# A change to a kernel

A Trainium2 kernel in raw Bass. Each change is traced through the code before it is run; then its result is given, and at the end why.

## The inputs

From the reference program:

~~~python
D_MODEL = 1024
BATCH = 1
SEQ = 512
DEPTH = 2
CHUNK = 64
N_MIXERS = 2
EPS = 1e-6
RET_HEADS = 4
RET_QK_DIM = D_MODEL // RET_HEADS
RET_V_DIM = 2 * D_MODEL // RET_HEADS
RET_QK_WIDTH = RET_HEADS * RET_QK_DIM
RET_WIDTH = RET_HEADS * RET_V_DIM
ROPE_BASE = 10000.0
ATT_HEADS = 16
ATT_HEAD_DIM = 2 * D_MODEL // ATT_HEADS
ATT_WIDTH = ATT_HEADS * ATT_HEAD_DIM
LEFT_CHUNKS = 8
BAND = (LEFT_CHUNKS + 1) * CHUNK
MAX_REL = 2 * CHUNK
N_RET_LAYERS = (DEPTH + 1) // 2
N_ATT_LAYERS = DEPTH // 2
DEPTH_2 = 1
D_MIX = 1024
GDN_HEADS = 4
GDN_HEAD_DIM = 128
GDN_WIDTH = 512
GDN_CONV = 4
GDN_CHUNK = 64
DSA_HEADS = 4
DSA_HEAD_DIM = 64
DSA_WIDTH = 256
DSA_Q_RANK = 256
DSA_KV_RANK = 128
IDX_HEADS = 4
IDX_DIM = 64
DSA_TOPK_MAX = 256
Q_BLOCK = 128
CONV_CH = 256
CONV_WIDTH = 31
MEM_LEN = 256
XA_HEADS = 4
XA_HEAD_DIM = 128
XA_WIDTH = 512
D_FF = 4 * D_MODEL
N_IN = 3 * GDN_WIDTH + GDN_WIDTH + 2 * GDN_HEADS + DSA_Q_RANK + DSA_KV_RANK + IDX_DIM + IDX_HEADS + 2 * CONV_CH
def setup_inputs(seed=0):
    out = dict(first_inputs(seed))
    for name, value in second_inputs(seed + 1).items():
        if name != "x":
            out[name + "_2"] = value
    return out
def setup_inputs(seed=0):
    import zlib
    import numpy as np
    out = dict(_drawn_inputs(seed))
    spreads = {}
    factors = {'att_q_g': 6.611,
     'att_k_g': 7.118,
     'norm_mix_2': 3.734,
     'gdn_norm_2': 8.0,
     'dsa_q_norm_2': 8.0,
     'dsa_k_norm_2': 8.0,
     'conv_dw_b_2': 6.028,
     'conv_ln_g_2': 28.724,
     'conv_ln_b_2': 22.474,
     'norm_mem_2': 8.0,
     'norm_cross_2': 8.0,
     'xa_q_norm_2': 8.0,
     'xa_k_norm_2': 8.0,
     'norm_mlp_2': 12.751}
    for name, (base, spread) in spreads.items():
        noise = np.random.default_rng([zlib.crc32(name.encode()), seed]).standard_normal(out[name].shape)
        drawn = base * np.exp(spread * noise) if base else spread * noise
        out[name] = __import__('jax').numpy.asarray(drawn.astype(out[name].dtype))
    for name, factor in factors.items():
        out[name] = (out[name] * factor).astype(out[name].dtype)
    return out
~~~

## The kernel

This version passes the check below. Parts that the changes do not touch are left out, as marked.

~~~python
from contextlib import ExitStack
import numpy as np
import concourse.bass as bass
from concourse import mybir
ALU = mybir.AluOpType
ACT = mybir.ActivationFunctionType
AX = mybir.AxisListType
F32 = mybir.dt.float32
F32R = mybir.dt.float32r
I32 = mybir.dt.int32
P = 128
D = 1024
S = 512
KT = D // P
NT = S // P
# ... lines 16 to 24 left out
MEM = 256
XH, XD = 4, 128
# ... lines 27 to 37 left out
PI_BELOW = 3.1415925
FINAL = 'mlp_out1'
DIRECT_2 = ['mem_2', 'w_in_2', 'dsa_w_qb_2', 'dsa_w_qi_2', 'dsa_w_kvb_2', 'w_out_2', 'xa_wq_2', 'xa_wkv_2', 'xa_wo_2', 'mlp_w1_2', 'mlp_w2_2']
REGION = 108 * 1024
# ... lines 42 to 48 stand in the diff
    ("c", KT), ("norm_g0", KT), ("norm_g1", KT), ("ada_b0", 3 * KT), ("ada_b1", 3 * KT),
    ("ret_gn_g", 2 * KT), ("att_q_g", 1), ("att_k_g", 1), ("norm_mix", KT), ("norm_mem", KT),
    ("norm_cross", KT), ("norm_mlp", KT), ("gdn_conv", 12 * GDN_TAPS), ("gdn_a_log", GH),
    ("gdn_dt_bias", GH), ("gdn_norm", 1), ("dsa_q_norm", 1), ("dsa_k_norm", 1),
# ... lines 53 to 62 left out
CONST = {"ident": (0, P), "causal": (P, P), "cumsum": (2 * P, P), "halves": (3 * P, 2)}
NCONST = 3 * P + 2
class Steps:
# ... lines 66 to 68 left out
    def done(self, name=None):
        self.count += 1
        if name is not None:
            self.marks[name] = (self.count, self.loop)
        return self.sem, 1
# ... lines 74 to 80 left out
    def at(self, name, i=None):
        value, loop = self.known.get(name, (1, None))
        if loop is None:
            return self.sem, value
        per, start, first = self.known["loop " + loop]
        return self.sem, (i - first) * per + value
# ... lines 87 to 91 left out
    def after(self, name, turns):
        value, loop = self.known.get(name, (1, None))
        per, start, first = self.known.get("loop " + str(loop), (0, 0, 0))
        return self.sem, (turns - 1) * per + value
def build(nc, ins, out, known):
    ctx = ExitStack()
    with ctx:
# ... lines 99 to 108 left out
        sq = sb("sq", [P, 2, S])
# ... lines 110 to 114 left out
        xT = sb("xT", [P, KT, S])
# ... lines 116 to 126 left out
        ident = const[:, 0:P]
# ... lines 128 to 133 left out
        acc = [ctx.enter_context(nc.psum_tensor(f"acc{b}", [P, S], F32)) for b in range(2)]
        sc = [ctx.enter_context(nc.psum_tensor(f"sc{b}", [P, S], F32)) for b in range(2)]
        ob = [ctx.enter_context(nc.psum_tensor(f"ob{b}", [P, S], F32)) for b in range(2)]
# ... lines 137 to 141 left out
        unit_used = sem("unit_used")
# ... lines 143 to 151 left out
        PE = Steps(sem("tensor_steps"), known.get("PE", {}))
        AC = Steps(sem("scalar_steps"), known.get("AC", {}))
        V = Steps(sem("vector_steps"), known.get("V", {}))
# ... lines 155 to 159 left out
        def at(name, shape, offset, dt=F32):
            size = 4
            for n in shape[1:]:
                size *= n
            assert offset + size <= REGION, (name, offset + size)
            return nc.alloc_sbuf_tensor_at(name, shape, dt, offset=region + offset)
# ... lines 166 to 168 left out
        W = 64 * KB
# ... lines 170 to 172 left out
        x_tok = at("x_tok", [P, NT, D], W)
# ... lines 174 to 247 left out
        mh = at("mem_high", [P, KT, MEM], 48 * KB, F32R)
        ml = at("mem_low", [P, KT, MEM], 56 * KB, F32R)
        mn = at("mem_normed", [P, KT, MEM], 56 * KB)
        xq = at("xa_q", [P, XH, S], 64 * KB)
        xk = at("xa_k", [P, XH, MEM], 72 * KB)
# ... lines 253 to 257 left out
        fscale = at("mlp_scale", [P, S], W + 16 * KB)
# ... lines 259 to 287 left out
        U = {}
# ... lines 289 to 295 left out
        def product(e, bank, u, c, rhs_high, rhs_low, start=True, stop=True, k1=KT, inputs=None, late=None, hook=None):
            s = c % RING
            e.wait_ge(split_done, u + 1)
            for k in range(k1):
                if inputs is not None:
                    e.wait_ge(*V.at(f"{inputs}h{k}"))
                if late is not None and late[0] == k:
                    e.wait_ge(*late[1])
                e.matmul(bank[:, :], wh[:, s, k, :], rhs_high(k), start=(start and k == 0), stop=False)
                e.matmul(bank[:, :], wh[:, s, k, :], rhs_low(k), start=False, stop=False)
                last = e.matmul(bank[:, :], wl[:, s, k, :], rhs_high(k), start=False,
                                stop=(stop and k == k1 - 1))
                if k == k1 - 1:
                    last.then_inc(unit_used, 1)
                if hook is not None:
                    hook(k)
        def feat(e, bank, u, c, inputs=None):
            product(e, bank, u, c, lambda k: hh[:, k, :], lambda k: hl[:, k, :], inputs=inputs)
        def pair(e, u, c, inputs=None, free=None, high=None, low=None, hooks={}):
            high, low = (hh, hl) if high is None else (high, low)
            order = [(0, 0), (0, 1)]
            for k in range(KT):
                order += [(1, k)] + ([(0, k + 2)] if k + 2 < KT else [])
            for n, (b, k) in enumerate(order):
                s = (c + b) % RING
                if n in hooks:
                    hooks[n]()
                if k == 0:
                    e.wait_ge(split_done, u + b + 1)
                    if free is not None:
                        e.wait_ge(*free[b])
                if b == 0 and inputs is not None:
                    e.wait_ge(*V.at(f"{inputs}h{k}"))
                e.matmul(acc[b][:, :], wh[:, s, k, :], high[:, k, :], start=(k == 0), stop=False)
                e.matmul(acc[b][:, :], wh[:, s, k, :], low[:, k, :], start=False, stop=False)
                last = e.matmul(acc[b][:, :], wl[:, s, k, :], high[:, k, :], start=False, stop=(k == KT - 1))
                if k == KT - 1:
                    last.then_inc(unit_used, 1)
        def tok(e, u, c, tag, free, lh=hh, ll=hl, tiles=NT, between=None, banks=acc):
            s = c % RING
            assert s % 2 == 0
            e.wait_ge(split_done, u + 2)
            for t in range(tiles):
                if t % 2 == 0:
                    e.wait_ge(*free[t // 2])
                o = banks[t // 2][:, (t % 2) * 256:(t % 2 + 1) * 256].rearrange("p (a n) -> p a n", a=2)
                for k in range(KT):
                    h, l = lh[:, k, t * P:(t + 1) * P], ll[:, k, t * P:(t + 1) * P]
                    e.matmul(o, h, wh[:, s:s + 2, k, :], start=(k == 0), stop=False)
                    e.matmul(o, h, wl[:, s:s + 2, k, :], start=False, stop=False)
                    last = e.matmul(o, l, wh[:, s:s + 2, k, :], start=False, stop=(k == KT - 1))
                if t == tiles - 1:
                    last.then_inc(unit_used, 2)
                elif t % 2 == 1:
                    last.then_inc(*PE.done(tag))
                if between is not None and t in between:
                    between[t]()
        def columns(e, x, c0, start, stop, name=None, n=NT, parts=P, of=None):
            for t in range(n):
                last = e.matmul(st[:, c0 + t:c0 + t + 1], x[:, t * P:(t + 1) * P],
                                (ones if of is None else of)[0:parts, 0:1],
                                start=(start is True or (start == "first" and t == 0)),
                                stop=(stop is True or (stop == "last" and t == n - 1)))
            if name is not None:
                last.then_inc(*PE.done(name))
        def step(e, ins, steps, name=None):
            ins.then_inc(*steps.done(name))
            e.wait_ge(*steps.last())
# ... lines 364 to 376 left out
        def spread(e, name, n=NT, c0=0, bank=None):
            for t in range(n):
                last = e.transpose((bc if bank is None else bank)[:, t * P:(t + 1) * P],
                                   rs[:, 0, c0 + t:c0 + t + 1].to_broadcast([P, P]), ident)
            last.then_inc(*PE.done(name))
        def squares(e, tag, ready, xin=None, n=S):
            for k in range(KT):
# ... lines 384 to 386 left out
                e.activation(sq[:, k % 2, 0:n], (xT if xin is None else xin)[:, k, :], ACT.Square)\
                 .then_inc(*AC.done(f"{tag}sq{k}"))
        def square_sums(e, tag, nt=NT):
            for k in range(KT):
                e.wait_ge(*AC.at(f"{tag}sq{k}"))
                columns(e, sq[:, k % 2, :], 0, "first" if k == 0 else False,
                        "last" if k == KT - 1 else False, f"{tag}cols{k}", n=nt)
        def stream_sums(e, tag, ready):
            e.wait_ge(*ready)
            columns(e, dg, 0, "first", "last", f"{tag}cols{KT - 1}")
# ... lines 397 to 402 left out
        def norm_vector(e, tag, g, bias=None, xin=None, normed=None, hhi=None, hlo=None, n=S):
            xin, normed, hhi, hlo = (xT, hn, hh, hl) if xin is None else (xin, normed, hhi, hlo)
# ... lines 405 to 429 left out
        def out_squares(e, tag, turns, tiles, before=None):
            with e.Fori(0, turns) as i:
# ... lines 432 to 434 left out
                for b in range(tiles):
                    e.wait_ge(*V.at(f"{tag}x{b}", i))
                    e.activation(sq[:, b % 2, :].unsqueeze(1), xT[:, bass.ds(i * tiles + b, 1), :], ACT.Square)\
# ... lines 438 to 443 left out
        def flat_high(e, tag, name, j, g):
            e.wait_ge(*V.at(f"{name}x{j}"))
            e.activation(hh[:, j, :], xT[:, j, :], ACT.Copy, scale=sm(g, j, 1)).then_inc(*AC.done(f"{tag}hi{j}"))
        def flat_add(e, name, j):
            e.wait_ge(unit_used, U[name] + j + 1)
            e.tensor_tensor(xT[:, j, :], acc[j % 2][:, :], xT[:, j, :], ALU.add).then_inc(*V.done(f"{name}x{j}"))
        def flat_low(e, tag, j, g):
            e.wait_ge(*AC.at(f"{tag}hi{j}"))
            e.scalar_tensor_tensor(out=hl[:, j, :], in0=xT[:, j, :], scalar=sm(g, j, 1), in1=hh[:, j, :].bitcast(F32),
                                   op0=ALU.mult, op1=ALU.subtract).then_inc(*V.done(f"{tag}h{j}"))
        def out_tensor(e, tag, free, ready, gaps=None, between=None):
            c = U[tag]
            def turn(i):
                for half in range(2):
                    for b in range(2):
                        if half == 0:
# ... lines 460 to 466 stand in the diff
                        if gaps is not None and half == 0 and isinstance(i, int) and i == 0:
                            gaps[b]()
            if between is not None:
                for i in range(KT // 2):
                    turn(i)
                return
            turn(0)
            with e.Fori(1, KT // 2) as i:
                turn(i)
        def out_vector(e, tag, gate, between=None, sums=True):
# ... lines 477 to 479 left out
            with e.Fori(0, KT // 2) as i:
                V.enter(tag, i)
                for b in range(2):
                    x = xT[:, bass.ds(i * 2 + b, 1), :]
                    p = acc[b][:, :].unsqueeze(1)
                    e.wait_ge(unit_used, c + i * 4 + b + 3)
# ... lines 486 to 509 left out
        def _(e):
# ... lines 511 to 515 left out
            for t in range(NT):
                e.dma_start(x_tok[:, t, :], ins["x"][0, t * P:(t + 1) * P, :]).then_inc(x_in[t], 16)
            def load_ada0(n):
                part, k0 = ADA_PART[n]
                for j in range(KT // 2):
                    e.dma_start(ada_w0[n][:, 2 * j:2 * j + 2, :],
                                rows(ins["ada_w"][0], 2 * j, 2 * j + 2, part * D + k0 * P, S)).then_inc(ada_in[n][j], 16)
            load_ada0(0)
            load_ada0(1)
            w = ins["ret_w_in"][0]
# ... lines 526 to 539 left out
            for k in range(KT):
                e.dma_start(ada_g0[:, k, :], ins["ada_w"][0, k * P:(k + 1) * P, 2 * D:3 * D]).then_inc(gate_in[k], 16)
# ... lines 542 to 550 left out
            load_out("ret_out", ins["ret_w_out"][0])
            w1 = ins["att_w_in"][0]
# ... lines 553 to 556 left out
            load_out("att_out", ins["att_w_out"][0])
            wm = ins["w_in_2"][0]
            for p, (name, j) in enumerate(MIX):
                u = U["mix"] + p
                if name == "small":
                    load(u, u, 0, rows(ins["w_small"], 0, KT, 0))
                else:
                    c0 = MIX_COLUMN[name] + j * P
                    load(u, u, 0, wm[:, c0:c0 + P].rearrange("(k p) n -> p k n", p=P))
            def load_flat(name, w, k1, turns):
                with e.Fori(0, turns) as i:
                    for j in range(4):
# ... lines 569 to 576 stand in the diff
                load_flat(f"mlp_in{half}", w, KT, 4)
                load_out(f"mlp_out{half}", ins["mlp_w2_2"][0], 16 * half)
            PARTS = [(0, 2), (2, 4), (4, 6), (6, 7), (7, 8)]
            for k0, k1 in PARTS:
                e.wait_ge(*AC.at(f"outc{k1 - 1}"))
                e.dma_start(out.rearrange("b (t p) d -> p (b t) d", p=P)[:, :, k0 * P:k1 * P],
                            x_tok[:, :, k0 * P:k1 * P]).then_inc(out_done, 16)
            e.wait_ge(out_done, 16 * len(PARTS))
        @block.gpsimd
        def _(e):
            def split(s, turn, k1=KT):
                u = turn * RING + s
                e.wait_ge(raw_full[s], turn * 16 + 16)
                if not isinstance(turn, int):
                    e.wait_ge(unit_used, u - RING + 1)
# ... lines 592 to 594 left out
                for k0 in range(0, k1, KT // 2):
                    low = e.tensor_tensor(wl[:, s, k0:k0 + KT // 2, :], raw[:, s, k0:k0 + KT // 2, :],
# ... lines 597 to 605 left out
            split_turns(1, U["mix"] // RING)
            def split_high(u):
                s = u % RING
                e.wait_ge(raw_full[s], u // RING * 16 + 16)
                e.wait_ge(unit_used, u - RING + 1)
                e.sem_inc(slot_free, 1)
                e.tensor_scalar(wh[:, s, :, :], raw[:, s, :, :], 1.0, 1.0, ALU.mult, ALU.mult).then_inc(high_done, 1)
            def split_low(u, half):
                s, k0 = u % RING, half * KT // 2
                e.wait_ge(high_done, u + 1)
                low = e.tensor_tensor(wl[:, s, k0:k0 + KT // 2, :], raw[:, s, k0:k0 + KT // 2, :],
# ... lines 617 to 626 left out
            for p in range(len(MIX)):
                split_high(U["mix"] + p)
                split_low(U["mix"] + p, 0)
                split_low(U["mix"] + p, 1)
                if p >= 12:
                    add_taps(p - 12)
            def every(x):
                return x.unsqueeze(1).to_broadcast([P, GH, P])
# ... lines 635 to 638 left out
            def first_inverse(t):
                e.tensor_tensor(gTT[:, t, :, :], every(ident), gM0[t // 2][:, t % 2, :, :], ALU.subtract)\
# ... lines 641 to 646 left out
            e.wait_ge(unit_used, U["mix"] + len(MIX))
            first_inverse(0)
            for n in range(SLOTS):
# ... lines 650 to 656 left out
                if 4 <= n < 16:
                    u = U["mix_out"] + (n - 4) // 3
# ... lines 659 to 662 left out
            split_turns(U["mix_out"] // RING + 1, U["xa_out"] // RING)
            split_turns(U["xa_out"] // RING, U["mlp_in0"] // RING, XH)
            split_turns(U["mlp_in0"] // RING, total_units // RING)
        @block.scalar
        def _(e):
            count_from(e, AC)
            e.dma_start(small[:, :], ins["small"]).then_inc(small_in, 16)
            e.dma_start(const[:, :], ins["const"]).then_inc(const_in, 16)
            e.dma_start(pos[:, :], ins["positions"].to_broadcast([P, S])).then_inc(pos_in, 16)
            e.wait_ge(small_in, 16)
            e.activation(cond[:, 1, :], sm("c"), ACT.Tanh, scale=0.5).then_inc(*AC.done("cond_tanh"))
            def x_out(t, half):
                n = 2 * t + half
                e.wait_ge(*PE.at(f"x{n}"))
                e.activation(xT[:, 4 * half:4 * half + 4, t * P:(t + 1) * P],
                             ob[half][:, :].rearrange("p (k n) -> p k n", k=4), ACT.Copy).then_inc(*AC.done(f"x{n}"))
            for t in range(NT):
# ... lines 680 to 682 left out
                e.activation(sq[:, :, :].rearrange("p a n -> p (a n)"), x_tok[:, t, :], ACT.Square,
# ... lines 684 to 686 left out
            e.dma_start(dec[:, :], ins["decay"][0]).then_inc(decay_in, 16)
            e.dma_start(glev[:, :, :], ins["levels"].rearrange("p (l n) -> p l n", l=LEVELS)).then_inc(levels_in, 16)
# ... lines 689 to 697 left out
            with e.Fori(0, RH) as i:
# ... lines 699 to 701 left out
                for j, dst in enumerate((q_[:, 0, :], q_[:, 1, :], k_[:, 0, :], k_[:, 1, :])):
                    e.wait_ge(unit_used, c + j + 1)
                    e.activation(dst, (acc + ob)[j][:, :], ACT.Copy).then_inc(*AC.done(f"r_qk{j}"))
                for n in range(2):
                    for b in range(2):
                        if b == 0:
                            e.wait_ge(*PE.at(f"r_v{n}", i))
                        else:
                            e.wait_ge(unit_used, c + 6 + 2 * n)
# ... lines 711 to 713 left out
                def gate(n):
                    e.wait_ge(unit_used, c + 9 + n)
# ... lines 716 to 718 left out
                for n in range(4):
# ... lines 720 to 722 left out
                    e.activation(sq[:, n % 2, :], ob[n % 2][:, :], ACT.Square).then_inc(*AC.done(f"r_sq{n}"))
# ... lines 724 to 734 left out
            e.wait_ge(*V.after("r_yl3", RH))
            e.wait_ge(decay_in, 16 * (RH + 1))
            def load_ada1(k):
                if k >= 2:
                    e.wait_ge(*V.at(f"ada1sum{k - 2}"))
                e.dma_start(ada_w1[:, k % 2, :], ins["ada_w"][1, k * P:(k + 1) * P, :]).then_inc(ada1_in[k % 2], 16)
            def ret_out_square(n):
# ... lines 742 to 744 left out
                e.activation(sq[:, n % 2, :], xT[:, n, :], ACT.Square).then_inc(*AC.done(f"ret_outsq{n}"))
# ... lines 746 to 762 left out
            def att_evict(i, t, j):
                c = U["att"] + i * 8
                dst = (aq, ak)[j // 2][:, j % 2, :]
                e.wait_ge(unit_used, c + j + 1)
                if j >= 2:
                    e.wait_ge(*PE.at(f"{t}cols{j - 2}", i))
                e.activation(sq[:, j % 2, :], acc[j % 2][:, :], ACT.Square).then_inc(*AC.done(f"{t}sq{j}"))
# ... lines 770 to 787 left out
            def att_value(i, t, b):
                c = U["att"] + i * 8
                e.wait_ge(*(PE.at(f"{t}v", i) if b == 0 else (unit_used, c + 6)))
# ... lines 791 to 794 left out
            def att_gate(i, t, h):
                e.wait_ge(unit_used, U["att"] + i * 8 + 7 + h)
# ... lines 797 to 838 left out
            for n in range(KT):
# ... lines 840 to 842 left out
                e.activation(sq[:, n % 2, :], xT[:, n, :], ACT.Square).then_inc(*AC.done(f"att_outsq{n}"))
                e.activation(ph[:, n, :], xT[:, n, :], ACT.Copy, scale=sm("norm_mix", n, 1)).then_inc(*AC.done(f"nphi{n}"))
            e.dma_start(wqb[:, :, :], ins["dsa_w_qb_2"][0].rearrange("(k p) n -> p k n", p=P)).then_inc(dsa_w_in, 16)
            e.dma_start(wqi[:, :, :], ins["dsa_w_qi_2"][0].rearrange("(k p) n -> p k n", p=P)).then_inc(dsa_w_in, 16)
# ... lines 847 to 849 left out
            def mix_evict(p):
                name, j = MIX[p]
                x = acc[p % 2]
                e.wait_ge(*(V.at(f"nms{p}") if p < 2 else (unit_used, U["mix"] + p + 1)))
# ... lines 854 to 891 left out
            def gdn_square(i):
# ... lines 893 to 895 left out
                e.activation(gsq[:, i % 2, :], gqkv[:, FEATURE[name] + h, :], ACT.Square).then_inc(*AC.done(f"g_sq{i}"))
# ... lines 897 to 913 left out
            for p in range(len(MIX)):
# ... lines 915 to 917 left out
                if p == 1:
                    for k in range(3, KT):
                        mix_high(k)
                    for a, b in ((0, 0), (DD, 0), (2 * DD, DD)):
                        e.dma_start(wkvb[:, a:a + DD], ins["dsa_w_kvb_2"][0][:, b:b + DD]).then_inc(dsa_w_in, 16)
                if p == 6:
                    e.wait_ge(*V.at("pads"))
                    for j in range(2):
# ... lines 926 to 928 left out
                        e.activation(dsq[:, j, :], ob[j][:, :], ACT.Square).then_inc(*AC.done(f"d_sq{j}"))
# ... lines 930 to 940 left out
                if p == 8:
# ... lines 942 to 944 left out
                    e.activation(dsq[:, 0, :], bc[:, :], ACT.Square).then_inc(*AC.done("d_sq2"))
# ... lines 946 to 981 left out
                if p == 11:
                    e.wait_ge(*V.at("c_centered1"))
                    for j in range(2):
                        e.activation(csq[:, j, :], co[:, j, :], ACT.Square).then_inc(*AC.done(f"c_sq{j}"))
# ... lines 986 to 1056 left out
            for t in range(NT):
# ... lines 1058 to 1062 left out
                e.activation(sq[:, t % 2, :].rearrange("p (h n) -> p h n", h=GH), heads(ob[t % 2]), ACT.Square)\
# ... lines 1064 to 1068 left out
            e.dma_start(m_tok[:, :, :], ins["mem_2"].rearrange("b (t p) d -> p (b t) d", p=P)).then_inc(mem_in, 16)
            def memory_out(k):
                e.wait_ge(*PE.at(f"m{k}"))
                e.activation(mT[:, k, :], ob[k % 2][:, 0:MEM], ACT.Copy).then_inc(*AC.done(f"m{k}"))
            e.wait_ge(mem_in, 16)
            for n in range(2):
                if n:
                    e.wait_ge(*AC.at("nkss0"))
                e.activation(msq[:, :], m_tok[:, n, :], ACT.Square, accum_out=tc[:, n, 0:1]).then_inc(*AC.done(f"nkss{n}"))
            def memory_high(k):
                e.wait_ge(*V.at(f"nkt{k}"))
                e.activation(mh[:, k, :], mn[:, k, :], ACT.Copy).then_inc(*AC.done(f"nkhi{k}"))
            for j in range(KT):
                flat_high(e, "nx", "mix_out", j, "norm_cross")
                if j >= 2:
                    e.wait_ge(*V.at(f"mix_outss{j - 2}"))
                e.activation(sq[:, j % 2, :], xT[:, j, :], ACT.Square).then_inc(*AC.done(f"mix_outsq{j}"))
                if 1 <= j <= 4:
                    memory_out(2 * j - 2)
                    memory_out(2 * j - 1)
                if 3 <= j <= 4:
# ... lines 1090 to 1101 stand in the diff
                e.wait_ge(unit_used, U["xa_q"] + 1 + h)
                e.wait_ge(*PE.at(f"x_cols{h - 2 if h >= 2 else h + 6}"))
                e.activation(sq[:, h % 2, :], acc[h % 2][:, :], ACT.Square).then_inc(*AC.done(f"x_sq{h}"))
                e.activation(xq[:, h, :], acc[h % 2][:, :], ACT.Copy, scale=qk_gain[:, 2:3]).then_inc(*AC.done(f"x_q{h}"))
            def cross_exp(h):
                e.wait_ge(*V.at(f"x_nm{h}"))
                for t in range(NT):
                    r = 4 * h + t
                    e.activation(xS[:, h, t, :], xS[:, h, t, :], ACT.Exp, bias=amax[:, 0, r:r + 1],
                                 accum_out=amax[:, 1, r:r + 1]).then_inc(*AC.done(f"x_exp{h}{t}"))
            cross_query(0)
            cross_query(1)
# ... lines 1114 to 1121 stand in the diff
                    e.activation(xP[:, h % 2, n, :], bankx[n][:, :], ACT.Copy).then_inc(*AC.done(f"x_ptc{h}{n}"))
                e.wait_ge(*PE.at(f"x_o{h}"))
                e.activation(Mh[:, h, :], ob[h % 2][:, :], ACT.Copy).then_inc(*AC.done(f"x_hi{h}"))
            for j in range(KT):
                flat_high(e, "nf", "xa_out", j, "norm_mlp")
                e.activation(fsq[:, j, :], xT[:, j, :], ACT.Square).then_inc(*AC.done(f"nfsq{j}"))
            for half in range(2):
                if half:
                    e.wait_ge(*PE.at("nfbc"))
                    e.activation(fscale[:, :], bc[:, :], ACT.Copy).then_inc(*AC.done("nfscale"))
                    e.wait_ge(unit_used, U["mlp_out0"] + 16)
                with e.Fori(0, 4) as i:
                    AC.enter(f"mlp{half}_scalar", i)
                    for j in range(4):
                        b = j % 2
                        e.wait_ge(unit_used, U[f"mlp_in{half}"] + j + 1 + i * 4)
                        e.wait_ge(*(V.at(f"f{half}yl{j + 2}", i - 1) if j < 2 else V.at(f"f{half}yl{j - 2}", i)))
                        e.activation(sq[:, b, :], acc[b][:, :], ACT.Relu).then_inc(*AC.done(f"f{half}r{j}"))
                        e.wait_ge(*V.at(f"f{half}y{j}", i))
                        e.activation(Yh[:, bass.ds(i * 4 + j, 1), :], sq[:, b, :].unsqueeze(1), ACT.Copy)\
                         .then_inc(*AC.done(f"f{half}yh{j}"))
# ... lines 1143 to 1149 stand in the diff
            count_from(e, PE)
            e.wait_ge(const_in, 16)
            for t in range(NT):
                e.wait_ge(x_in[t], 16)
                for half in range(2):
                    if t >= 1:
                        e.wait_ge(*AC.at(f"x{2 * t + half - 2}"))
                    for k in range(4):
                        last = e.transpose(ob[half][:, k * P:(k + 1) * P],
                                           x_tok[:, t, (4 * half + k) * P:(4 * half + k + 1) * P], ident)
# ... lines 1160 to 1174 left out
            with e.Fori(0, RH) as i:
                PE.enter("ret_tensor", i)
                c = U["ret"] + i * 12
                pair(e, c, U["ret"], "n0", [V.at(f"r_g{j + 2}", i - 1) for j in range(2)])
# ... lines 1179 to 1181 left out
                tok(e, c + 4, U["ret"] + 4, "r_v0", [AC.at("r_qk0", i), AC.at("r_qk1", i)])
                tok(e, c + 6, U["ret"] + 6, "r_v1", [AC.at("r_v00", i), AC.at("r_v01", i)])
# ... lines 1184 to 1195 left out
                for n in range(4):
# ... lines 1197 to 1202 left out
                    if n >= 1:
                        e.wait_ge(*AC.at(f"r_sq{n - 1}", i))
                        columns(e, sq[:, (n - 1) % 2, :], 0, "first" if n == 1 else False, False, f"r_cols{n - 1}")
# ... lines 1206 to 1208 left out
                columns(e, sq[:, 1, :], 0, False, "last", "r_cols3")
# ... lines 1210 to 1216 left out
            ready = [V.after("r_yl3", RH // 2), V.after("r_yl3", RH)]
            free = [V.after("r_g2", RH), V.after("r_g3", RH)]
# ... lines 1219 to 1224 left out
            for n in range(0, KT, 2):
                for half in range(2):
                    for b in range(2):
# ... lines 1228 to 1236 left out
                        product(e, acc[b], u, u, lambda k: Yh[:, 8 * half + k, :], lambda k: Yl[:, 8 * half + k, :],
# ... lines 1238 to 1240 left out
            columns(e, dg, 0, "first", False)
            e.wait_ge(*AC.at(f"ret_outsq{KT - 1}"))
            columns(e, sq[:, 1, :], 0, False, "last", f"n1cols{KT - 1}")
# ... lines 1244 to 1680 left out
            def mix_out_half(j, k0):
                u = U["mix_out"] + j
# ... lines 1683 to 1689 left out
                if k0 == 0:
                    last.then_inc(unit_used, 1)
# ... lines 1692 to 1700 left out
            def out_flat(name, ready, k1, between=None):
                e.wait_ge(*ready)
                for j in range(KT):
                    if j >= 2:
                        e.wait_ge(*V.at(f"{name}x{j - 2}"))
                    if name == "mix_out" and j < 2:
                        mix_out_half(j, 0)
                    else:
                        product(e, acc[j % 2], U[name] + j, U[name] + j, lambda k: Mh[:, k, :], lambda k: Ml[:, k, :], k1=k1)
                    if between is not None and j:
                        between(j - 1)
            def memory_turned(k):
# ... lines 1713 to 1716 left out
                for t in range(2):
                    last = e.transpose(ob[k % 2][:, t * P:(t + 1) * P], m_tok[:, t, k * P:(k + 1) * P], ident)
                last.then_inc(*PE.done(f"m{k}"))
            def memory_steps(j):
                if j < 4:
                    memory_turned(2 * j)
                    memory_turned(2 * j + 1)
                if j == 3:
# ... lines 1725 to 1737 stand in the diff
                last.then_inc(unit_used, 1)
# ... lines 1739 to 1750 stand in the diff
            for h in range(2):
                e.wait_ge(*AC.at(f"x_sq{h}"))
                columns(e, sq[:, h, :], 4 * h, True, True, f"x_cols{h}")
            def cross_scores(h):
                if h == 0:
                    e.wait_ge(*V.at(f"x_kn{XH - 1}"))
                for n in range(2):
                    if h:
                        e.wait_ge(*V.at(f"x_s{h - 1}{n}"))
                    for t in range(2 * n, 2 * n + 2):
                        last = e.matmul(sc[n][:, (t % 2) * MEM:(t % 2 + 1) * MEM], xq[:, h, t * P:(t + 1) * P],
                                        xk[:, h, :], start=True, stop=True)
                    last.then_inc(*PE.done(f"x_sc{h}{n}"))
            for h in range(2):
                e.wait_ge(*AC.at(f"x_q{h}"))
                feat(e, acc[h], U["xa_q"] + 2 + h, U["xa_q"] + 2 + h)
                cross_scores(h)
# ... lines 1768 to 1779 stand in the diff
                    for t in range(NT):
                        last = e.transpose(bankx[n][:, t * P:(t + 1) * P], xS[:, h, t, n * P:(n + 1) * P], ident)
                    last.then_inc(*PE.done(f"x_pt{h}{n}"))
# ... lines 1783 to 1788 left out
                last.then_inc(*PE.done(f"x_o{h}"))
            out_flat("xa_out", V.at("x_lo3"), 4)
            def turned(k):
                e.wait_ge(*V.at(f"{FINAL}x{k % 2}", k // 2))
# ... lines 1793 to 1799 stand in the diff
                    turned(2 * i - 2 + b)
                if i == KT // 2 - 1 and half == 1 and b == 1 and k == 3:
# ... lines 1802 to 1809 stand in the diff
                    for j in range(2, 4):
                        e.wait_ge(*AC.at(f"f{half}r{j - 2}", i))
                        feat(e, acc[j % 2], c + j + i * 4, c + j)
                    PE.leave(4)
# ... lines 1814 to 1820 stand in the diff
            turned(KT - 1)
        @block.vector
        def _(e):
            count_from(e, V)
# ... lines 1825 to 1854 left out
            def ada_part(n):
# ... lines 1856 to 1858 left out
                step(e, e.tensor_tensor(picked, sc[n % 2][:, :].rearrange("p (k n) -> p k n", k=4),
                                        ident.unsqueeze(1).to_broadcast([P, 4, P]), ALU.mult), V)
# ... lines 1861 to 1866 left out
            def normed(k):
                e.scalar_tensor_tensor(out=hn[:, k, :], in0=xT[:, k, :], scalar=gain[:, 0, k:k + 1], in1=bc[:, :],
# ... lines 1869 to 1892 left out
            with e.Fori(0, RH) as i:
# ... lines 1894 to 1921 left out
                def rest(n):
                    e.wait_ge(*AC.at(f"r_yh{n}", i))
                    e.tensor_tensor(Yl[:, bass.ds(i * 4 + n, 1), :], o_[n].unsqueeze(1),
# ... lines 1925 to 1945 left out
            def ret_out_add(n):
                e.wait_ge(unit_used, U["ret_out"] + n // 2 * 4 + n % 2 + 3)
# ... lines 1948 to 2057 left out
            def att_out_add(n):
                e.wait_ge(unit_used, U["att_out"] + n // 2 * 4 + n % 2 + 3)
# ... lines 2060 to 2086 left out
            def mix_scaled(p):
                e.wait_ge(*V.at("nmscale"))
                e.wait_ge(unit_used, U["mix"] + p + 1)
# ... lines 2090 to 2289 left out
            e.wait_ge(unit_used, U["mix"] + len(MIX))
# ... lines 2291 to 2419 left out
            def memory_normed(k):
                e.scalar_tensor_tensor(out=mn[:, k, :], in0=mT[:, k, :], scalar=sm("norm_mem", k, 1), in1=bc[:, 0:MEM],
                                       op0=ALU.mult, op1=ALU.mult).then_inc(*V.done(f"nkt{k}"))
            def memory_low(k):
                e.wait_ge(*AC.at(f"nkhi{k}"))
                e.tensor_tensor(ml[:, k, :], mn[:, k, :], mh[:, k, :].bitcast(F32), ALU.subtract).then_inc(*V.done(f"nkh{k}"))
            for j in range(KT):
                flat_add(e, "mix_out", j)
                flat_low(e, "nx", j, "norm_cross")
# ... lines 2429 to 2442 left out
            e.wait_ge(*PE.at("x_cols7"))
            step(e, e.tensor_scalar(rs[:, 1, 16:24], st[:, 16:24], 1.0 / XD, EPS, ALU.mult, ALU.add), V)
            roots(e, 16, 8, "xk_root")
            for h in range(XH):
                e.wait_ge(*PE.at(f"x_bc{h}"))
                e.tensor_tensor(xk[:, h, :], xk[:, h, :], (bc, ob[0], ob[1], sc[1])[h][:, 0:MEM], ALU.mult)\
                 .then_inc(*V.done(f"x_kn{h}"))
            def query_roots(n):
# ... lines 2451 to 2455 left out
                step(e, e.scalar_tensor_tensor(out=rs[:, 1, a:a + 8].rearrange("p (h t) -> p h t", h=2),
                                               in0=st[:, a:a + 8].rearrange("p (h t) -> p h t", h=2), scalar=1.0 / XD,
                                               in1=rs[:, 2, 24:24 + NT].unsqueeze(1).to_broadcast([P, 2, NT]),
                                               op0=ALU.mult, op1=ALU.add), V, f"x_qr{n}")
                roots(e, a, 8, None)
                step(e, e.tensor_scalar(rs[:, 0, a:a + 8], rs[:, 0, a:a + 8], XD ** -0.5, None, ALU.mult), V)
            def cross_softmax(h):
                for t in range(NT):
                    e.wait_ge(*PE.at(f"x_sc{h}{t // 2}"))
                    r = 4 * h + t
                    e.tensor_scalar(xS[:, h, t, :], sc[t // 2][:, (t % 2) * MEM:(t % 2 + 1) * MEM],
# ... lines 2467 to 2480 left out
            for h in range(XH):
# ... lines 2482 to 2487 left out
                if h < XH - 2:
# ... lines 2489 to 2491 left out
            cross_low(XH - 1)
            for j in range(KT):
                flat_add(e, "xa_out", j)
# ... lines 2495 to 2502 left out
            def mlp_out(half):
                c = U[f"mlp_out{half}"]
                with e.Fori(0, KT // 2) as i:
                    V.enter(f"mlp_out{half}", i)
# ... lines 2507 to 2514 stand in the diff
                    V.enter(f"mlp{half}_vector", i)
                    for j in range(4):
                        x = sq[:, j % 2, :]
# ... lines 2518 to 2521 left out
                        e.tensor_tensor(Yl[:, y, :], x.unsqueeze(1), Yh[:, y, :].bitcast(F32), ALU.subtract)\
# ... lines 2523 to 2530 left out
                mlp_out(half)
    return {"PE": (PE.marks), "AC": AC.marks, "V": V.marks, "G": G.marks, "VG": VG.marks}
def constants():
# ... lines 2534 to 2539 left out
    put("ident", i == j)
# ... lines 2541 to 2586 left out
def program(nc, given):
    ins = {name: nc.dram_tensor(f"in_{name}", list(v.shape), mybir.dt.from_np(v.dtype), kind="ExternalInput").ap()
           for name, v in given.items()}
    out = nc.dram_tensor("out", [1, S, D], F32, kind="ExternalOutput").ap()
    return ins, out
def kernel(**inputs):
# ... lines 2593 to 2597 left out
    for _ in range(2):
        nc = bacc.Bacc("TRN2", target_bir_lowering=False, num_devices=1, dynamic_dma_scratch_size=1024)
        ins, out = program(nc, given)
        known = build(nc, ins, out, known)
    r = run_bass_kernel_spmd(nc, [{f"in_{name}": v for name, v in given.items()}], core_ids=[0])
    return r.results[0]["out"]
~~~

## The check

Each version is built for the chip and then run in the instruction-level simulator with its race detector on. The run must end, and the outputs must be finite and agree with the reference within bounds. A version can fail by a data race, a semaphore race, a deadlock, NaN or inf, wrong values, a read of memory that it has not written, or a refusal by the build. The simulator fills memory that was never written with NaN and refuses most reads of bytes that still belong to an earlier tile.

## Change 1, to the kernel above

~~~diff
--- before.py
+++ after.py
@@ -42,7 +42,7 @@
 ROW = S * 4
 UNITS = [
     ("ret", RH * 12), ("ret_out", 16), ("att", AH // 2 * 8), ("att_out", 16),
-    ("mix", 24), ("mix_out", 8), ("xa_kv", 8), ("xa_q", 4), ("xa_out", 8),
+    ("mix", 24), ("mix_out", 8), ("xa_k", 4), ("xa_q", 4), ("xa_v", 4), ("xa_out", 8),
     ("mlp_in0", 16), ("mlp_out0", 16), ("mlp_in1", 16), ("mlp_out1", 16),
 ]
 SMALL_WIDTHS = [
@@ -460,7 +460,7 @@
                             e.wait_ge(*(free[b] if isinstance(i, int) and i == 0 else V.at(f"{tag}x{b}", i - 1)))
                         if b == 0 and isinstance(i, int) and i == 0:
                             e.wait_ge(*ready[half])
-                        product(e, acc[b], c + i * 4 + 2 * half + b, c + 2 * half + b,
+                        product(e, ob[b], c + i * 4 + 2 * half + b, c + 2 * half + b,
                                 lambda k: Yh[:, 8 * half + k, :], lambda k: Yl[:, 8 * half + k, :],
                                 start=(half == 0), stop=(half == 1),
                                 hook=None if between is None else lambda k: between(i, half, b, k))
@@ -569,8 +569,9 @@
                         c = U[name] + j
                         load(c + i * 4, c, i, rows(w, 0, k1, (i * 4 + j) * P), k1=k1)
             load_flat("mix_out", ins["w_out_2"][0], KT, 2)
-            load_flat("xa_kv", ins["xa_wkv_2"][0], KT, 2)
+            load_flat("xa_k", ins["xa_wkv_2"][0], KT, 1)
             load_flat("xa_q", ins["xa_wq_2"][0], KT, 1)
+            load_flat("xa_v", ins["xa_wkv_2"][0][:, XH * XD:], KT, 1)
             load_flat("xa_out", ins["xa_wo_2"][0], 4, 2)
             for half in range(2):
                 w = ins["mlp_w1_2"][0][:, half * 2048:(half + 1) * 2048]
@@ -1090,12 +1091,12 @@
                     for k in range(4 * (j - 3), 4 * (j - 2)):
                         memory_high(k)
             for h in range(XH):
-                e.wait_ge(unit_used, U["xa_kv"] + 1 + h)
+                e.wait_ge(unit_used, U["xa_k"] + 1 + h)
                 e.wait_ge(*(PE.at(f"x_cols{h + 2}") if h >= 2 else V.at(f"mix_outss{KT - 2 + h}")))
-                e.activation(sq[:, h % 2, 0:MEM], acc[h % 2][:, 0:MEM], ACT.Square).then_inc(*AC.done(f"x_sq{h + 4}"))
-                e.activation(xk[:, h, :], acc[h % 2][:, 0:MEM], ACT.Copy).then_inc(*AC.done(f"x_k{h}"))
-            for j in range(2):
-                e.wait_ge(unit_used, U["xa_kv"] + 6 + 2 * j)
+                e.activation(sq[:, h % 2, 0:MEM], ob[h % 2][:, 0:MEM], ACT.Square).then_inc(*AC.done(f"x_sq{h + 4}"))
+                e.activation(xk[:, h, :], ob[h % 2][:, 0:MEM], ACT.Copy).then_inc(*AC.done(f"x_k{h}"))
+            def cross_values(j):
+                e.wait_ge(unit_used, U["xa_v"] + 2 + 2 * j)
                 e.activation(xv[:, :, j * 256:(j + 1) * 256], acc[j][:, :].rearrange("p (t n) -> p t n", t=2),
                              ACT.Copy).then_inc(*AC.done(f"x_v{j}"))
             def cross_query(h):
@@ -1114,8 +1115,11 @@
             cross_query(2)
             cross_exp(0)
             cross_query(3)
+            cross_exp(1)
+            cross_values(0)
+            cross_values(1)
             for h in range(XH):
-                if h < XH - 1:
+                if 1 <= h < XH - 1:
                     cross_exp(h + 1)
                 for n in range(2):
                     e.wait_ge(*PE.at(f"x_pt{h}{n}"))
@@ -1143,7 +1147,7 @@
                     AC.leave(4)
             for k in range(KT):
                 e.wait_ge(*PE.at(f"out{k}"))
-                e.activation(x_tok[:, :, k * P:(k + 1) * P], ob[k % 2][:, :].rearrange("p (t n) -> p t n", t=NT),
+                e.activation(x_tok[:, :, k * P:(k + 1) * P], acc[k % 2][:, :].rearrange("p (t n) -> p t n", t=NT),
                              ACT.Copy).then_inc(*AC.done(f"outc{k}"))
         @block.tensor
         def _(e):
@@ -1725,13 +1729,13 @@
                     norm_spread(e, "nk", 2)
             out_flat("mix_out", V.at(f"g_lo{GH - 1}"), KT, memory_steps)
             for h in range(XH):
-                u = U["xa_kv"] + h
-                e.wait_ge(*(V.at(f"mix_outx{KT - 2 + h}") if h < 2 else AC.at(f"x_k{h - 2}")))
+                u = U["xa_k"] + h
+                e.wait_ge(*AC.at(f"m{KT - 2 + h}" if h < 2 else f"x_k{h - 2}"))
                 e.wait_ge(split_done, u + 1)
                 for k in range(KT):
                     if h == 0:
                         e.wait_ge(*V.at(f"nkh{k}"))
-                    o = acc[h % 2][:, 0:MEM]
+                    o = ob[h % 2][:, 0:MEM]
                     e.matmul(o, wh[:, u % RING, k, :], mh[:, k, :], start=(k == 0), stop=False)
                     e.matmul(o, wh[:, u % RING, k, :], ml[:, k, :], start=False, stop=False)
                     last = e.matmul(o, wl[:, u % RING, k, :], mh[:, k, :], start=False, stop=(k == KT - 1))
@@ -1739,12 +1743,13 @@
                 if h:
                     e.wait_ge(*AC.at(f"x_sq{h + 3}"))
                     columns(e, sq[:, (h - 1) % 2, :], 16 + 2 * (h - 1), True, True, f"x_cols{h + 3}", n=2)
-            tok(e, U["xa_kv"] + 4, U["xa_kv"] + 4, "", [AC.at("x_k2")], mh, ml, 2, banks=acc[0:1])
-            e.wait_ge(*AC.at("x_sq7"))
-            columns(e, sq[:, 1, :], 22, True, True, "x_cols7", n=2)
-            tok(e, U["xa_kv"] + 6, U["xa_kv"] + 6, "", [AC.at("x_k3")], mh, ml, 2, banks=acc[1:2])
-            pair(e, U["xa_q"], U["xa_q"], "nx", [AC.at("x_v0"), AC.at("x_v1")])
+            def last_key_sums():
+                e.wait_ge(*AC.at("x_sq7"))
+                columns(e, sq[:, 1, :], 22, True, True, "x_cols7", n=2)
+            pair(e, U["xa_q"], U["xa_q"], "nx", [V.at(f"mix_outx{KT - 2 + b}") for b in range(2)],
+                 hooks={4: last_key_sums})
             e.wait_ge(*V.at("xk_root"))
+            e.wait_ge(*AC.at("x_k3"))
             for h in range(XH):
                 spread(e, f"x_bc{h}", 2, c0=16 + 2 * h, bank=(bc, ob[0], ob[1], sc[1])[h])
             columns(e, dg, 24, True, True, "nxcols")
@@ -1768,12 +1773,16 @@
                 e.wait_ge(*V.at("x_qr0"))
                 e.wait_ge(*AC.at(f"x_sq{h + 2}"))
                 columns(e, sq[:, h, :], 4 * h + 8, True, True, f"x_cols{h + 2}")
-            e.wait_ge(*AC.at("x_q2"))
-            e.wait_ge(*AC.at("x_q3"))
+            tok(e, U["xa_v"], U["xa_v"], "", [AC.at("x_q2")], mh, ml, 2, banks=acc[0:1])
+            cross_scores(2)
+            tok(e, U["xa_v"] + 2, U["xa_v"] + 2, "", [AC.at("x_q3")], mh, ml, 2, banks=acc[1:2])
             for h in range(XH):
-                if h < XH - 2:
-                    cross_scores(h + 2)
+                if h == 1:
+                    cross_scores(3)
                 e.wait_ge(*V.at(f"x_norm{h}"))
+                if h == 0:
+                    e.wait_ge(*AC.at("x_v0"))
+                    e.wait_ge(*AC.at("x_v1"))
                 for n in range(2):
                     if h:
                         e.wait_ge(*AC.at(f"x_ptc{h - 1}{n}"))
@@ -1793,7 +1802,7 @@
                 if k >= 2:
                     e.wait_ge(*AC.at(f"outc{k - 2}"))
                 for t in range(NT):
-                    last = e.transpose(ob[k % 2][:, t * P:(t + 1) * P], xT[:, k, t * P:(t + 1) * P], ident)
+                    last = e.transpose(acc[k % 2][:, t * P:(t + 1) * P], xT[:, k, t * P:(t + 1) * P], ident)
                 last.then_inc(*PE.done(f"out{k}"))
             def final_turned(i, half, b, k):
                 if i and half == 0 and k == 3:
@@ -1802,8 +1811,6 @@
                     turned(KT - 2)
             for half in range(2):
                 c = U[f"mlp_in{half}"]
-                if half:
-                    e.wait_ge(*V.after("mlp_out0x1", KT // 2))
                 with e.Fori(0, 4) as i:
                     PE.enter(f"mlp_in{half}", i)
                     pair(e, c + i * 4, c, "nf" if half == 0 else None, [AC.at(f"f{half}r{j + 2}", i - 1) for j in range(2)])
@@ -1814,7 +1821,7 @@
                 if half == 0:
                     e.wait_ge(*V.at("nfss"))
                     columns(e, dg, 0, "first", "last", "nfcols")
-                out_tensor(e, f"mlp_out{half}", [AC.after(f"f{half}r{b + 2}", 4) for b in range(2)],
+                out_tensor(e, f"mlp_out{half}", [V.after(f"mlp_out0x{b}", KT // 2) if half else V.at("x_lo3") for b in range(2)],
                            [V.after(f"f{half}yl3", 2), V.after(f"f{half}yl3", 4)],
                            None if half else [lambda: None, lambda: norm_spread(e, "nf")],
                            final_turned if half else None)
@@ -2507,8 +2514,8 @@
                     for b in range(2):
                         x = xT[:, bass.ds(i * 2 + b, 1), :]
                         e.wait_ge(unit_used, c + i * 4 + b + 3)
-                        step(e, e.tensor_tensor(acc[b][:, :], acc[b][:, :], fscale[:, :], ALU.mult), V)
-                        e.tensor_tensor(x, acc[b][:, :].unsqueeze(1), x, ALU.add).then_inc(*V.done(f"mlp_out{half}x{b}"))
+                        step(e, e.tensor_tensor(ob[b][:, :], ob[b][:, :], fscale[:, :], ALU.mult), V)
+                        e.tensor_tensor(x, ob[b][:, :].unsqueeze(1), x, ALU.add).then_inc(*V.done(f"mlp_out{half}x{b}"))
                     V.leave(KT // 2)
             for half in range(2):
                 with e.Fori(0, 4) as i:
~~~

### Trace

1. The hunks in order.
 - UNITS: `("xa_kv", 8), ("xa_q", 4)` becomes `xa_k 4, xa_q 4, xa_v 4`.
 - `out_tensor`: the target goes from acc[b] to ob[b].
 - Loads: `load_flat` of xa_k, xa_q and xa_v, the last from columns `XH * XD:`.
 - Scalar keys: read ob[h%2]. The value copies become `cross_values(j)`, called after `cross_exp(1)`. The loop's exp is guarded by `1 <= h < XH - 1`.
 - Scalar output copies: acc[k%2] instead of ob.
 - Tensor keys: ob, freed by AC m6, m7 and x_k. `last_key_sums` becomes a hook of the query pair, and a wait on x_k3 is added.
 - Tensor values: the two `tok` calls move after x_cols3, with `cross_scores(2)` between them, and `cross_scores(3)` goes to h == 1.
 - Final transposes: into acc. The wait on mlp_out0x1 before mlp_in1 is removed, and `out_tensor` gets new free waits.
 - Vector mlp_out: reads and writes ob.

2. Units. ret 48, ret_out 16, att 64, att_out 16, mix 24 and mix_out 8 put xa_k at 176, xa_q at 180, xa_v at 184 and xa_out at 188. The old sum was 8+4+... with xa_out also at 188. The RING line is left out. Loads advance by four units per turn, and the starts are multiples of 4. Loads run in the order k, q, v, and PE consumes 176..179, then 180..183, then 184..187. `unit_used` stays one counter in unit order. A split of unit 184 needs `unit_used` 181 with a ring of four, reached after the first query unit. `tok` asserts an even slot; 184 and 186 satisfy it.

3. Value columns. The old second turn read columns (4+j)*128 = 512.. of xa_wkv_2. The new slice starts at XH*XD = 512 and reads j*128. These are the same columns, and slicing before `rows` has the same shape as the mlp_w1 load.

4. Keys in ob. Could a memory transpose still sit in ob? k=6 used ob[0] and k=7 used ob[1]. `memory_out(k)` signals `m{k}` after the copy, and heads 0 and 1 wait on m6 and m7. Scalar reaches m7 at j=4 of its mix_out loop, which needs no key product. Heads 2 and 3 wait on x_k0 and x_k1, the last reads of those banks. mh and ml are covered by `nkh{k}`. The sq slots for heads 0 and 1 still wait for mix_outss6 and mix_outss7.

5. Key sums. PE emits x_cols4 (sq[0]), x_cols5 (sq[1]) and x_cols6 (sq[0]) at h=1,2,3. Scalar's h=2 and h=3 wait on x_cols4 and x_cols5. x_cols7 is now at order entry 4 of the pair and waits x_sq7, which needs only `unit_used` 180 and x_cols5. No cycle arises. `start=True` there clears bits in st's bank, not in acc's, so the open groups in acc[0] and acc[1] survive. `cross_query(1)` waits x_cols7 before rewriting sq[1].

6. Query pair in acc. Its last contents are mix_out j=6 and j=7. The free list is V mix_outx6 and mix_outx7, one per bank, so Vector's adds are finished.

7. Spreads write bc, ob[0], ob[1] and sc[1]. ob[0] and ob[1] were last read by x_k2 and x_k3. The added wait on x_k3 covers both, since x_k3 is the later step on Scalar. Vector's read of st for the key roots precedes xk_root, which PE waits on before nxcols writes st.

8. Values. acc[0] was last read by x_q2 and acc[1] by x_q3; the two `tok` calls wait on exactly those. Each call increments `unit_used` by 2, giving 186 and 188. `cross_values(0)` waits 184+2 and `cross_values(1)` waits 184+4. Both readings match.

9. Is there a cycle between Scalar, Vector and PE? Scalar runs queries 0, 1, 2, exp 0, query 3, exp 1, values 0 and 1. exp 1 needs scores 1, which PE issues before the values. tok 0 needs x_q2, scores(2) needs x_s10 and x_s11 from Vector's head 1 softmax, and tok 1 needs x_q3. x_q3 sits after exp 0, which depends on scores(0). Scores(3) at h=1 waits x_s20 and x_s21, from scores(2) already issued. In the loop Scalar does exp 2 at h=1 and exp 3 at h=2; with 0 and 1 earlier, all four heads occur once. Vector's exact order in its loop is left out, but scores 2 and 3 keep their order relative to the x_norm waits. The count closes.

10. Do transposes into `bankx` meet the value copies? Its definition is left out. If it is acc, the h == 0 waits on x_v0 and x_v1 precede the first transposes. The same waits order xv before x_o0. Heads after that wait on x_ptc.

11. mh (48..56 KB) and ml (56..64 KB) now live until the value products, while Vector writes xS for heads 0 and 1 before that. xq (64..72) and xk (72..76) do not overlap them. The offsets of xS, xv and xP are left out. xP and Mh are first written after x_pt0 and x_o0, behind the value products in PE order. Only xS could overlap harmfully, and the printed lines do not show its address. This stays open without a finding.

12. mlp_out in ob. For half 0, ob was last read for x_hi and x_lo; the free wait V x_lo3 follows x_lo2, and each x_lo waits on its Mh copy by its nature. PE also passed that wait for xa_out. Turns 1..3 wait on `mlp_out0x{b}` of i-1. For half 1 the first turn waits `V.after(mlp_out0x{b}, 4)`. Vector's printed scale and add use ob[b], matching. Vector reads ob twice and fscale from SBUF, so at most one PSUM input per instruction.

13. The removed wait before mlp_in1. acc is no longer touched by mlp_out0, so only Scalar's Relu reads matter. With E the Scalar count after the half 0 loop and 8 visible steps per turn, nfscale makes the start E+1. `AC.at("f1r2", -1)` is E+1-8+5 = E-2, past f0r2 at E-3. `AC.at("f1r3", -1)` is E, past f0r3 at E-1. Both banks are free at trip 0; trips 1 to 3 use the true previous turn. Yh is still guarded by Scalar's wait on `U["mlp_out0"] + 16`. hh and hl are not rewritten. sq is guarded by the f1yl waits.

14. Final transposes in acc. `turned(0)` runs at i=1 and waits `mlp_out1x0` of turn 0. Vector reaches that after its half 1 loop, whose yl3 follows the last Relu read of acc. Later k waits outc{k-2}, which now reads acc[k%2]. Vector works in ob meanwhile, so banks are disjoint.

15. Other users of `out_tensor`. The printed ret_out calls `product` on acc directly. The att_out tensor part is left out; its vector side is unrolled per n, as ret_out's is, and does not suit `V.at(..., i - 1)`. The printed lines show only mlp callers. `out_vector` still names acc, but Vector's printed mlp uses its own `mlp_out`.

16. Weighing. Every moved bank has a wait on its last reader, the unit order matches load, split and use, and no cycle was found. The riskiest new access is mlp_in1 writing acc without the old Vector wait, closed by `AC.at(f"f{half}r{j + 2}", i - 1)` at E-2 and E. The residual risk is xS's unseen placement against the longer life of mh and ml. The forecast is a pass.

Verdict before the run: it passes the check (chance of passing: 80 in 100).

### Result

The version passed the check. It also gave the right result on a Trainium2 chip.

## Why change 1 passed

A near version failed with a data race:

~~~text
PsumBankConflict: PSUM bank conflict (core 0): PE WRITE(ob1) and the earlier Activation READ(ob1) both use PSUM bank 5, partitions 0-31, and nothing orders them: the earlier instruction is Activation instruction #759 and engine PE is only synchronized with Activation instructions through #758.
Prior Instruction I-2688 : ACT Activation out=[dt.float32@xa_k_142_set+768:[[1024, 128], [1, 256]]] in=[dt.float32@ob1_set:[[512, 128], [1, 256]], 0, 1, 0] func=ActivationFunctionType.Copy  update:S[scalar_steps]++1
[cut]
~~~

From that version to this one:

~~~diff
--- before.py
+++ after.py
@@ -1750,4 +1750,5 @@
                  hooks={4: last_key_sums})
             e.wait_ge(*V.at("xk_root"))
+            e.wait_ge(*AC.at("x_k3"))
             for h in range(XH):
                 spread(e, f"x_bc{h}", 2, c0=16 + 2 * h, bank=(bc, ob[0], ob[1], sc[1])[h])
~~~

The easiest place to break is the spread bank list `(bc, ob[0], ob[1], sc[1])[h]`. Before the change the keys were in `acc`, so the spreads did not meet a key copy in `ob`. Now Scalar reads `ob[h % 2]` twice per head: first the Square that signals `x_sq{h + 4}`, then the Copy that signals `x_k{h}`.

PE's chain to the spreads runs through `V.at("xk_root")`. Vector gets there after `x_cols7`, and PE issues `x_cols7` after `x_sq7`. That covers the Square of head 3 but not the Copy after it. `e.wait_ge(*AC.at("x_k3"))` closes that gap, and also covers `x_k2` on `ob[0]`, an earlier Scalar step.

The near version lacks only this line. Its message names the pair: PE's write of `ob1` and Activation #759, a Copy from `ob1` into `xa_k` at +768, which is head 3 (3 * 256). PE was synchronized only through #758, the `x_sq7` Square by program order.

The rule comes from the message and the skill's PSUM page: two engines on one bank and quadrant need an order between them. By that page an overlap on the chip raises PSUM_COLLISION; the near version on a chip is not run.

The trace in hindsight. The forecast was right. Step 7 decided it: it names `x_k2` and `x_k3` as last readers of `ob[0]` and `ob[1]` and closes them with the added wait, though it does not say that `xk_root` alone reaches only `x_sq7`.

The recounts agree: units 176, 180, 184, 188; `unit_used` 186 and 188; E-2 and E against reads at E-3 and E-1.

Step 2 assumed a ring of four. Step 10 left `bankx` open, step 11 the place of `xS`, step 15 the `att_out` caller, and step 12 took the `x_lo` wait "by its nature"; all rest on left-out lines. The simulator's pass shows no fault there in its run, and the chip result was right too.

To carry over. When a product moves to a PSUM bank that a later PE write reuses, find the last of several reads by the other engine and check that the wait covers that one, since a chain through an earlier read of the same bank stops one instruction short.
